# A change to a kernel

A Trainium2 kernel in raw Bass. Each change is traced through the code before it is run; then its result is given, and at the end why.

## The inputs

From the reference program:

~~~python
D_MODEL = 1024
BATCH = 1
SEQ = 512
DEPTH = 2
N_MIXERS = 2
N_A_LAYERS = (DEPTH + 1) // 2
N_B_LAYERS = DEPTH // 2
CONV_KERNEL = 31
POOL_WINDOWS = (2, 4, 8, 16)
N_POOL_GROUPS = len(POOL_WINDOWS)
POOL_GROUP_DIM = D_MODEL // N_POOL_GROUPS
D_FF = ((8 * D_MODEL // 3 + 127) // 128) * 128
FFN_CONV_KERNEL = 3
RMS_EPS = 1e-6
LN_EPS = 1e-5
kernel_name = "hybrid_conformerconv_msnpool_convffn"
_drawn_inputs = setup_inputs
def setup_inputs(seed: int = 0) -> dict:
    key = jax.random.key(seed)
    ks = jax.random.split(key, 24)
    f32 = jnp.float32
    D, G, Cg = D_MODEL, N_POOL_GROUPS, POOL_GROUP_DIM
    nrm = lambda k, shape, sc: jax.random.normal(k, shape, f32) * sc
    gain = lambda k, shape: 1.0 + 0.05 * jax.random.normal(k, shape, f32)
    return {
        "x": jax.random.normal(ks[0], (BATCH, SEQ, D), f32),
        "norm_mix": gain(ks[1], (DEPTH, D)),
        "norm_ffn": gain(ks[2], (DEPTH, D)),
        "conv_w_pw1": nrm(ks[3], (N_A_LAYERS, D, 2 * D), D ** -0.5),
        "conv_b_pw1": nrm(ks[4], (N_A_LAYERS, 2 * D), 0.02),
        "conv_w_dw": nrm(ks[5], (N_A_LAYERS, CONV_KERNEL, D), CONV_KERNEL ** -0.5),
        "conv_b_dw": nrm(ks[6], (N_A_LAYERS, D), 0.02),
        "conv_ln_g": gain(ks[7], (N_A_LAYERS, D)),
        "conv_ln_b": nrm(ks[8], (N_A_LAYERS, D), 0.02),
        "conv_w_pw2": nrm(ks[9], (N_A_LAYERS, D, D), D ** -0.5),
        "conv_b_pw2": nrm(ks[10], (N_A_LAYERS, D), 0.02),
        "pool_w": nrm(ks[11], (N_B_LAYERS, G, Cg, Cg), Cg ** -0.5),
        "pool_b": nrm(ks[12], (N_B_LAYERS, D), 0.02),
        "pool_scale": gain(ks[13], (N_B_LAYERS, D)),
        "ffn_w_up": nrm(ks[14], (DEPTH, D, 2 * D_FF), D ** -0.5),
        "ffn_w_dw": nrm(ks[15], (DEPTH, FFN_CONV_KERNEL, D_FF), FFN_CONV_KERNEL ** -0.5),
        "ffn_b_dw": nrm(ks[16], (DEPTH, D_FF), 0.02),
        "ffn_w_down": nrm(ks[17], (DEPTH, D_FF, D), D_FF ** -0.5),
        "final_norm": gain(ks[18], (D,)),
    }
def setup_inputs(seed=0):
    import zlib
    import numpy as np
    out = dict(_drawn_inputs(seed))
    spreads = {}
    factors = {'conv_b_pw1': 4.253,
     'conv_ln_b': 5.035,
     'conv_b_pw2': 3.193,
     'pool_b': 4.289,
     'ffn_b_dw': 4.644}
    for name, (base, spread) in spreads.items():
        noise = np.random.default_rng([zlib.crc32(name.encode()), seed]).standard_normal(out[name].shape)
        drawn = base * np.exp(spread * noise) if base else spread * noise
        out[name] = __import__('jax').numpy.asarray(drawn.astype(out[name].dtype))
    for name, factor in factors.items():
        out[name] = (out[name] * factor).astype(out[name].dtype)
    return out
~~~

## The kernel

This version passes the check below. Parts that the changes do not touch are left out, as marked.

~~~python
import concourse.bass as bass
from concourse import mybir
from contextlib import ExitStack
P = 128
D = 1024
T = 512
FF = 2816
KD = D // P
KF = FF // P
UNIT = 8 * 2 * P
HALF = UNIT // 2
DOWN_K = KF // 2
DOWN_UNIT = DOWN_K * P
POOL_UNIT = 2 * 2 * 2 * P
TAPS = 31
PAD = TAPS - 1
WINDOWS = (2, 4, 8, 16)
GROUP = D // len(WINDOWS)
BLOCKS = T // P
HT = T // 2
BAND = 3 * P
START = 16
BAND_COLS = len(WINDOWS) * (BAND + START)
RMS_EPS = 1e-6
# ... lines 25 to 35 stand in the diff
M_UP[1] = M_POOL + 1
M_DOWN[1] = M_UP[1] + UP_STEPS
DRAINED_PW1, DRAINED_UP = 0, (PW1_STEPS, PW1_STEPS + UP_STEPS)
X_PW2, X_DOWN, X_POOL = 0, (KD, 3 * KD), 2 * KD
H_IN, H_PW2, H_DOWN, H_POOL = 0, KD, 2 * KD, 3 * KD
Q_IN, Q_PW2, Q_DOWN, Q_POOL = 0, KD, (2 * KD, 4 * KD), 3 * KD
S_IN, S_PW2, S_DOWN, S_POOL = 0, KD + 1, (2 * (KD + 1), 4 * (KD + 1)), 3 * (KD + 1)
# ... lines 43 to 65 stand in the diff
    ctx = ExitStack()
    with ctx:
        at = [nc.sbuf_base]
        def place(name, shape, dt, offset=None):
            size = 4
            for n in shape[1:]:
                size *= n
            size = (size + 31) // 32 * 32
            if offset is None:
                offset = at[0]
                at[0] += size
            return nc.alloc_sbuf_tensor_at(name, shape, dt, offset=offset)
        at[0] = (at[0] + 31) // 32 * 32
        par = place("par", [P, N_COLS], f32)
        ident = place("ident", [P, P], f32)
        ones = place("ones", [P, P], f32)
        mean_w = place("mean_w", [P, P], f32)
# ... lines 83 to 91 left out
        U_HI = at[0]
# ... lines 93 to 95 left out
        H_HI = at[0]
        h_hi = place("h_hi", [P, KD, T], f32r)
        H_LO = at[0]
        h_lo = place("h_lo", [P, KD, T], f32r)
        w_raw = [place(f"w_raw{s}", [P, UNIT], f32) for s in range(2)]
        w_hi = [place(f"w_hi{s}", [P, UNIT], f32r) for s in range(2)]
        w_lo = [place(f"w_lo{s}", [P, UNIT], f32r) for s in range(2)]
        rms = place("rms", [P, T], f32)
        sumsq = place("sumsq", [P, T], f32)
        sq = place("sq", [P, 2, T], f32)
        ACT_IN = at[0]
        act_in = place("act_in", [P, 2, 2 + T], f32)
        y = place("y", [P, 2, T], f32)
# ... lines 109 to 129 stand in the diff
        band = place("band", [P, BAND_COLS], f32r, ACT_IN)
        map_hi = place("map_hi", [P, BLOCKS, D], f32r, U_HI)
        map_lo = place("map_lo", [P, BLOCKS, D], f32r, U_HI + BLOCKS * D * 4)
        pool_sq = place("pool_sq", [P, KD, T], f32, U_HI + 2 * BLOCKS * D * 4)
        out_sb = place("out_sb", [P, KD, T], f32, U_HI)
        bank = [ctx.enter_context(nc.psum_tensor(f"bank{b}", [P, T], f32)) for b in range(8)]
        def sem(name):
            return ctx.enter_context(nc.semaphore(name))
        def sems(name, n=2):
# ... lines 139 to 148 stand in the diff
        stat_mm, root_done, rms_ready = sem("stat_mm"), sem("root_done"), sem("rms_ready")
        tok_root, tok_factor = sem("tok_root"), sem("tok_factor")
# ... lines 151 to 162 stand in the diff
        tap2_done, tap1_done, conv3_done = sems("tap2_done"), sems("tap1_done"), sems("conv3_done")
        silu_done, act_scaled = sems("silu_done"), sems("act_scaled")
        u_rounded, u_split = sems("u_rounded"), sems("u_split")
        band_loaded, band_rounded, pool_vecs = sem("band_loaded"), sem("band_rounded"), sem("pool_vecs")
        shifted = sem("shifted")
        map_mm, map_rounded, map_split = sem("map_mm"), sem("map_rounded"), sem("map_split")
        window_mm, start_scaled, start_added = sem("window_mm"), sem("start_scaled"), sem("start_added")
        half_mm, half_updated, half_squared = sem("half_mm"), sem("half_updated"), sem("half_squared")
        half_stat, half_root, half_factor, half_spread = sem("half_stat"), sem("half_root"), sem("half_factor"), sem("half_spread")
        out_ready = sem("out_ready")
        def col(name, i, n=1):
            return par[:, bass.ds(COL[name] + i, n)]
        def flat(ap):
            return ap.rearrange("p a t -> p (a t)")
        def chunk(tensor, c):
# ... lines 178 to 183 stand in the diff
        @block.sync
        def _(sp):
            sp.dma_start(par[:, :], vecs).then_inc(par_loaded, 16)
            sp.dma_start(x_res[:, 0:2, :], x_in[:, 0:2, :]).then_inc(x_loaded[0], 16)
            def load_step(source, first, m, columns):
                for s in range(2):
                    sp.wait_ge(w_split[s], m)
                    sp.dma_start(w_raw[s][:, 0:columns], source[first + s]).then_inc(raw_loaded[s], 16)
            sp.dma_start(w_raw[0][:, 0:HALF], w_pw1[0][:, 0:HALF]).then_inc(half_loaded, 16)
            sp.dma_start(w_raw[0][:, HALF:UNIT], w_pw1[0][:, HALF:UNIT]).then_inc(raw_loaded[0], 16)
            for q in range(1, 4):
# ... lines 195 to 202 stand in the diff
                if layer == 1:
                    for t in range(2):
                        sp.wait_ge(u_split[t], UP_STEPS)
                    sp.dma_start(band_raw[:, :], band_in).then_inc(band_loaded, 16)
                    load_step(w_pool, 0, M_POOL, POOL_UNIT)
                with sp.Fori(0, UP_STEPS) as i:
                    load_step(w_up, 2 * i + 2 * UP_STEPS * layer, M_UP[layer] + i, UNIT)
                with sp.Fori(0, DOWN_STEPS) as e:
                    load_step(w_down, 2 * e + 2 * DOWN_STEPS * layer, M_DOWN[layer] + e, DOWN_UNIT)
            for h in range(2):
                for c in range(KD):
                    sp.wait_ge(out_ready, KD * h + c + 1)
                    sp.dma_start(out[:, c, h * HT:(h + 1) * HT], out_sb[:, c, h * HT:(h + 1) * HT]).then_inc(out_stored, 16)
            sp.wait_ge(out_stored, 16 * 2 * KD)
        @block.gpsimd
        def _(pool):
            nc.gpsimd.memset(ones[:, :], 1.0).then_inc(consts_set, 1)
            nc.gpsimd.memset(mean_w[:, :], 1.0 / D).then_inc(consts_set, 1)
            nc.gpsimd.memset(eps[:, 0:1], RMS_EPS).then_inc(consts_set, 1)
# ... lines 222 to 233 stand in the diff
                act.wait_ge(raw_loaded[s], 16 * (m + 1))
                act.wait_ge(unit_done[s], m)
                nc.scalar.activation(w_hi[s][:, 0:columns], w_raw[s][:, 0:columns], ACT.Copy).then_inc(w_rounded[s], 1)
            def round_x(c, norm, s_index, t):
                act.wait_ge(summed, s_index)
                nc.scalar.activation(sq[:, t, :], chunk(x_res, c), ACT.Square).then_inc(squared, 1)
                if norm is not None:
                    nc.scalar.activation(chunk(h_hi, c), chunk(x_res, c), ACT.Copy, scale=col(norm, c)).then_inc(h_rounded, 1)
# ... lines 242 to 248 left out
            for c in range(KD):
                act.wait_ge(x_loaded[c // 2], 16)
                nc.scalar.activation(h_hi[:, c, :], x_res[:, c, :], ACT.Copy, scale=col("mix0", c)).then_inc(h_rounded, 1)
                if c == 1:
                    act.wait_ge(half_loaded, 16)
                    nc.scalar.activation(w_hi[0][:, 0:HALF], w_raw[0][:, 0:HALF], ACT.Copy).then_inc(half_rounded, 1)
                    act.wait_ge(raw_loaded[0], 16)
                    nc.scalar.activation(w_hi[0][:, HALF:UNIT], w_raw[0][:, HALF:UNIT], ACT.Copy).then_inc(w_rounded[0], 1)
                if c >= 2:
                    square_in(c - 2)
            act.wait_ge(raw_loaded[1], 16)
# ... lines 260 to 266 stand in the diff
                nc.scalar.activation(warm[:, :], eps[:, 0:1], ACT.Sqrt)
            def root_by_token(n, offset):
                nc.scalar.activation(root_tok[:, :], bank[BANK_SUM][:, 0:BLOCKS], ACT.Sqrt, scale=1.0 / D, bias=eps[:, offset:offset + 1]).then_inc(tok_root, 1)
# ... lines 270 to 306 stand in the diff
                nc.scalar.activation(dev_sq[:, c, :], conv_out[:, c, :], ACT.Square).then_inc(dev_squared, 1)
            act.wait_ge(dev_summed, 1)
            root_by_token(0, 1)
            nc.scalar.activation(warm[:, :], eps[:, 0:1], ACT.Silu)
            for c in range(KD):
                act.wait_ge(normed, c + 1)
                nc.scalar.activation(conv_out[:, c, :], conv_out[:, c, :], ACT.Silu, scale=col("ln_g", c), bias=col("ln_b", c)).then_inc(swished, 1)
# ... lines 314 to 324 left out
            def up_step(layer, i, columns, first=False):
# ... lines 326 to 329 left out
                for t in range(2):
                    act.wait_ge(drained[t], f + i + 1)
                    w = COL["ffn_dw"] + 4 * (layer * KF + t) + 8 * i
                    nc.scalar.activation(y[:, t, :], act_in[:, t, 2:2 + T], ACT.Identity,
                                         scale=par[:, bass.ds(w + 2, 1)], bias=par[:, bass.ds(w + 3, 1)]).then_inc(tap2_done[t], 1)
# ... lines 335 to 397 left out
        def _(dve):
            V = nc.vector
            def split_unit(s, m, columns):
                dve.wait_ge(w_rounded[s], m + 1)
                V.tensor_tensor(w_lo[s][:, 0:columns], w_raw[s][:, 0:columns], as_f32(w_hi[s][:, 0:columns]), SUB).then_inc(w_split[s], 1)
# ... lines 403 to 417 left out
            for c in range(KD):
                dve.wait_ge(x_loaded[c // 2], 16)
                dve.wait_ge(h_rounded, H_IN + c + 1)
                V.scalar_tensor_tensor(h_lo[:, c, :], x_res[:, c, :], col("mix0", c), as_f32(h_hi[:, c, :]), MUL, SUB).then_inc(h_split, 1)
                if c == 1:
                    dve.wait_ge(half_rounded, 1)
                    V.tensor_tensor(w_lo[0][:, 0:HALF], w_raw[0][:, 0:HALF], as_f32(w_hi[0][:, 0:HALF]), SUB).then_inc(half_split, 1)
                    dve.wait_ge(w_rounded[0], 1)
                    V.tensor_tensor(w_lo[0][:, HALF:UNIT], w_raw[0][:, HALF:UNIT], as_f32(w_hi[0][:, HALF:UNIT]), SUB).then_inc(w_split[0], 1)
            split_unit(1, M_PW1, UNIT)
            for c in range(KD):
# ... lines 429 to 437 stand in the diff
                V.reciprocal(root_tok[:, :], root_tok[:, :]).then_inc(tok_factor, 1)
            dve.wait_ge(consts_set, CONSTS)
            dve.wait_ge(ident_loaded, 16)
# ... lines 441 to 497 stand in the diff
            clear_sums()
            spread_factors(0)
            dve.wait_ge(spread_mm, 1)
            def split_v(c):
                dve.wait_ge(v_rounded, c + 1)
                V.tensor_tensor(v_lo[:, c, :], conv_out[:, c, :], as_f32(v_hi[:, c, :]), SUB).then_inc(v_split, 1)
            for c in range(KD):
                V.tensor_tensor(conv_out[:, c, :], conv_out[:, c, :], bank[BANK_SUM][:, :], MUL).then_inc(normed, 1)
# ... lines 506 to 514 left out
                        V.scalar_tensor_tensor(x_res[:, c, :], bank[2 * s + t][:, :], col("b_pw2", c), x_res[:, c, :], ADD, ADD).then_inc(x_updated, 1)
# ... lines 516 to 557 left out
            for layer in range(DEPTH):
                if layer == 1:
# ... lines 560 to 574 left out
                    for c in range(KD):
                        w = WINDOWS[c // 2]
                        src, gain = bank[BANKS_WINDOW[c]], pool_gain[:, c:c + 1]
# ... lines 578 to 619 left out
        def _(pe):
            M = nc.tensor
            def three_passes(dst, s, w_at, hi, lo, start, stop):
                a, b = w_hi[s][:, w_at:w_at + P], w_lo[s][:, w_at:w_at + P]
                M.matmul(dst, a, hi, start=start, stop=False)
                M.matmul(dst, a, lo, start=False, stop=False)
                return M.matmul(dst, b, hi, start=False, stop=stop)
            def unit(s, m, hi, lo, before=None, whole=True):
                if whole:
                    pe.wait_ge(w_split[s], m + 1)
                for k in range(KD):
                    if before:
                        before(k)
                    for t in range(2):
                        last = three_passes(bank[2 * s + t][:, :], s, (2 * k + t) * P, hi[:, k, :], lo[:, k, :], k == 0, k == KD - 1)
                last.then_inc(unit_done[s], 1)
            def wait_drained(banks, count):
                for b in banks:
                    pe.wait_ge(drained[b], count)
            def sum_channels(n):
                pe.wait_ge(summed, (KD + 1) * (n + 1))
                M.matmul(bank[BANK_SUM][:, :], ones[:, :], sumsq[:, :], start=True, stop=True).then_inc(stat_mm, 1)
            def h_chunks(first, at_once):
                def before(k):
                    if k == 0 or k >= at_once:
                        pe.wait_ge(h_split, first + max(k + 1, at_once))
                return before
            def v_chunks(first):
# ... lines 648 to 676 stand in the diff
                return last
            def spread_blocks(dst, factors, blocks):
                for j in blocks:
                    last = M.matmul(dst[:, j * P:(j + 1) * P], factors[:, j:j + 1].broadcast_to([P, P]), ident[:, :], start=True, stop=True, skip_group_check=True)
                return last
            def spread(n):
                pe.wait_ge(tok_factor, n + 1)
                spread_blocks(bank[BANK_SUM], root_tok, range(BLOCKS)).then_inc(spread_mm, 1)
# ... lines 685 to 687 left out
            def first_chunks(k):
# ... lines 689 to 691 left out
                if k == KD // 2:
                    pe.wait_ge(w_split[0], M_PW1 + 1)
            def first_norm(k):
                if k == 4:
                    sum_channels(0)
            def second_norm(k):
                if k == 5:
                    pe.wait_ge(summed, (KD + 1) * 4)
# ... lines 700 to 711 stand in the diff
            for i in range(PW1_STEPS):
                for s in range(2):
# ... lines 714 to 725 stand in the diff
                sum_by_token(dev_sq[:, 2 * pair, :], start=pair == 0, stop=False)
            for c in (KD - 2, KD - 1):
                pe.wait_ge(dev_squared, c + 1)
                last = sum_by_token(dev_sq[:, c, :], start=False, stop=c == KD - 1)
            last.then_inc(dev_summed, 1)
# ... lines 731 to 744 left out
            def stat_half(h):
                dst = bank[BANKS_LAST[h][1]]
                pe.wait_ge(half_squared, h + 1)
                for b in range(2):
                    at_block = slice((2 * h + b) * P, (2 * h + b + 1) * P)
                    M.matmul(dst[:, b:b + 1], sumsq[:, at_block], ones[:, 0:1], start=b == 0, stop=False, skip_group_check=True)
                    last = M.matmul(dst[:, b:b + 1], sq[:, 1, at_block], ones[:, 0:1], start=False, stop=True, skip_group_check=True)
# ... lines 752 to 755 left out
            def last_half(h):
                dst, at_half = bank[BANKS_LAST[h][0]][:, h * HT:(h + 1) * HT], slice(h * HT, (h + 1) * HT)
                if h == 0:
                    pe.wait_ge(x_updated, X_DOWN[1] + KD - 2)
                for s in range(2):
                    pe.wait_ge(w_split[s], M_DOWN[1] + KD)
                    for k in range(DOWN_K):
                        kk = s * DOWN_K + k
                        last = three_passes(dst, s, k * P, u_hi[:, kk, at_half], u_lo[:, kk, at_half], kk == 0, kk == KF - 1)
# ... lines 765 to 770 left out
            def down_step(layer, j, tiles=2):
                for t in range(tiles):
# ... lines 773 to 775 left out
                    for s in range(2):
# ... lines 777 to 779 left out
                        for k in range(DOWN_K):
                            kk = s * DOWN_K + k
                            last = three_passes(bank[t][:, :], s, k * P, u_hi[:, kk, :], u_lo[:, kk, :], kk == 0, kk == KF - 1)
                        last.then_inc(unit_done[s], 1)
            for layer in range(DEPTH):
                if layer == 1:
                    for group in range(len(WINDOWS)):
                        slot = group // 2
# ... lines 788 to 793 left out
                        for j in range(BLOCKS):
                            for k in range(2):
                                c, at_w = 2 * group + k, ((group % 2) * 2 + k) * GROUP
                                tok_hi, tok_lo = h_hi[:, c, j * P:(j + 1) * P], h_lo[:, c, j * P:(j + 1) * P]
                                hi, lo = w_hi[slot][:, at_w:at_w + GROUP], w_lo[slot][:, at_w:at_w + GROUP]
                                first = M.matmul(map_bank(group, j), tok_hi, hi, start=k == 0, stop=False)
# ... lines 800 to 802 left out
                                last = M.matmul(map_bank(group, j), tok_lo, hi, start=False, stop=k == 1)
# ... lines 804 to 808 left out
                    for c in range(KD):
                        group, dst = c // 2, bank[BANKS_WINDOW[c]]
# ... lines 811 to 816 left out
                        parts = [m[:, j, c * P:(c + 1) * P] for j in range(BLOCKS) for m in (map_hi, map_lo)]
# ... lines 818 to 824 left out
                        for n in range(2):
                            last = M.matmul(dst[:, 0:START], parts[n], band[:, at_start:at_start + START], start=False, stop=n == 1, skip_group_check=True)
# ... lines 827 to 842 left out
def _columns(v):
    return v.reshape(-1, P).T
def _bands():
    import numpy as np
    token, position = np.arange(P)[:, None], np.arange(2 * P)[None, :]
    bands = [np.concatenate([np.zeros((P, P)), ((position >= token) & (position < token + w)) - w * (position == token)], axis=1) for w in WINDOWS]
    starts = [(position == token)[:, :START] * np.maximum(w - 1 - token, 0) for w in WINDOWS]
    return np.concatenate(bands + starts, axis=1).astype(np.float32)
def kernel(**inputs):
    import numpy as np
# ... lines 853 to 864 stand in the diff
    up = a["ffn_w_up"].reshape(DEPTH, KD, P, 2, UP_STEPS, 2 * P).transpose(0, 4, 3, 2, 1, 5).reshape(DEPTH * 2 * UP_STEPS, P, UNIT)
    down = a["ffn_w_down"].reshape(DEPTH, 2, DOWN_K, P, DOWN_STEPS, P).transpose(0, 4, 1, 3, 2, 5).reshape(DEPTH * 2 * DOWN_STEPS, P, DOWN_UNIT)
    pool = a["pool_w"][0].reshape(2, 2, 2, P, 2 * P).transpose(0, 3, 1, 2, 4).reshape(2, P, POOL_UNIT)
    arrays = {
        "x": a["x"][0].reshape(T, KD, P).transpose(2, 1, 0),
# ... lines 870 to 876 stand in the diff
    args = [nc.dram_tensor(k, v.shape, mybir.dt.float32, kind="ExternalInput").ap() for k, v in arrays.items()]
    out = nc.dram_tensor("out", (P, KD, T), mybir.dt.float32, kind="ExternalOutput").ap()
    build(nc, *args, out)
    r = run_bass_kernel_spmd(nc, [arrays], core_ids=[0])
    return np.ascontiguousarray(r.results[0]["out"].transpose(2, 1, 0).reshape(1, T, D))
~~~

## The check

Each version is built for the chip and then run in the instruction-level simulator with its race detector on. The run must end, and the outputs must be finite and agree with the reference within bounds. A version can fail by a data race, a semaphore race, a deadlock, NaN or inf, wrong values, a read of memory that it has not written, or a refusal by the build. The simulator fills memory that was never written with NaN and refuses most reads of bytes that still belong to an earlier tile.

## Change 1, to the kernel above

~~~diff
--- before.py
+++ after.py
@@ -25,11 +25,13 @@
 LN_EPS = 1e-5
 DEPTH = 2
 PW1_STEPS = 4
+CONV_UNITS = 8
 PW2_STEPS = 2
 UP_STEPS = KF // 2
 DOWN_STEPS = KD
 M_PW1 = 0
-M_PW2 = M_PW1 + PW1_STEPS
+M_CONV = M_PW1 + PW1_STEPS
+M_PW2 = M_CONV + CONV_UNITS // 4
 M_UP = [M_PW2 + PW2_STEPS, 0]
 M_DOWN = [M_UP[0] + UP_STEPS, 0]
 M_POOL = M_DOWN[0] + DOWN_STEPS
@@ -43,23 +45,23 @@
 COL = {}
 _at = 0
 for _name, _n in [("mix0", KD), ("mix1", KD), ("ffn0", KD), ("ffn1", KD), ("final", KD), ("b_pw1", 2 * KD),
-                  ("b_dw", KD), ("ln_g", KD), ("ln_b", KD), ("b_pw2", KD), ("pool_b", KD), ("pool_s", KD),
-                  ("w_dw", KD * TAPS), ("ffn_dw", DEPTH * KF * 4)]:
+                  ("b_dw", KD // 2), ("b_conv", CONV_UNITS), ("ln_g", KD), ("ln_b", KD), ("b_pw2", KD), ("pool_b", KD), ("pool_s", KD),
+                  ("w_dw", KD // 2 * TAPS), ("ffn_dw", DEPTH * KF * 4)]:
     COL[_name] = _at
     _at += _n
 N_COLS = _at
-PE_TAPS = [12, 12, 12, 15]
-DIAG_TAPS = [12, 12]
-EXTRA_TAPS = PE_TAPS[3] - DIAG_TAPS[1]
-SPLIT_TAPS = 26
-EARLY_TAPS = 22
+SHIFTS = (TAPS + 1) // 2
+HALF_CH = P // 2
+EVEN = (PAD + T) // 2
+EVEN_PITCH = EVEN + 1
+CONV_SLOT = (2, 0, 1, 3)
 BANK_SUM, BANK_MEAN = 4, 7
 BANK_IDLE = 3
 BANKS_LAST = [(1, 4, 5), (2, 6, 7)]
-BANKS_CONV = [(5, 6), (5, 6), (5, 6), (0, 1)]
+BANKS_ACC, BANKS_VAL = (4, 5), (6, 7)
 BANKS_MAP = [(2, 3), (5, 6), (7, 0), (2, 3)]
 BANKS_WINDOW = (4, 1, 5, 6, 7, 4, 5, 6)
-def build(nc, x_in, vecs, ident_in, band_in, w_pw1, w_pw2, w_up, w_down, w_pool, out):
+def build(nc, x_in, vecs, ident_in, band_in, w_pw1, w_conv, w_pw2, w_up, w_down, w_pool, out):
     f32, f32r = mybir.dt.float32, mybir.dt.float32r
     ALU, ACT = mybir.AluOpType, mybir.ActivationFunctionType
     MUL, ADD, SUB = ALU.mult, ALU.add, ALU.subtract
@@ -109,21 +111,16 @@
         v_hi, v_lo = u_lo[:, 0:KD, :], u_lo[:, KD:2 * KD, :]
         conv_out = place("conv_out", [P, KD, T], f32, U_HI)
         o = U_HI + KD * T * 4
-        glu = place("glu", [P, 2, PAD + T], f32, o)
-        glu_hi = place("glu_hi", [P, 4, PAD + T], f32r, o + 4352)
-        glu_lo = place("glu_lo", [P, 4, PAD + T], f32r, o + 4352 + 8704)
-        val, gate = y, act_in[:, :, 2:2 + T]
-        o_taps = o + 5 * 4352
-        tap_hi = place("tap_hi", [P, KD * TAPS], f32r, o_taps)
-        tap_lo = place("tap_lo", [P, KD * TAPS], f32r, o_taps + 1024)
-        o_diag = [o_taps + 2048, o_taps + 2048 + 4 * DIAG_TAPS[0] * P * 4]
-        diag_hi = [[place(f"diag_hi{q}{t}", [P, DIAG_TAPS[q], P], f32r, o_diag[q] + t * DIAG_TAPS[q] * P * 4)
-                    for t in range(2)] for q in range(2)]
-        diag_lo = [[place(f"diag_lo{q}{t}", [P, DIAG_TAPS[q], P], f32r, o_diag[q] + (2 + t) * DIAG_TAPS[q] * P * 4)
-                    for t in range(2)] for q in range(2)]
-        assert o_diag[1] + 4 * DIAG_TAPS[1] * P * 4 <= U_HI + 2 * KF * T * 4
-        extra_hi, extra_lo = [[place(f"extra_{part}{t}", [P, EXTRA_TAPS, P], f32r, H_LO + (2 * n + t) * EXTRA_TAPS * P * 4)
-                               for t in range(2)] for n, part in enumerate(("hi", "lo"))]
+        glu = place("glu", [P, 4, PAD + T + 2], f32, o)
+        glu_last = place("glu_last", [P, 2, PAD + T + 2], f32, o + 8704)
+        even_hi = place("even_hi", [P, 12, EVEN_PITCH], f32r, o + 13056)
+        even_lo = place("even_lo", [P, 12, EVEN_PITCH], f32r, o + 2 * 13056)
+        gate = act_in[:, :, 2:2 + T]
+        o += 3 * 13056
+        w_raw += [place("w_raw2", [P, UNIT], f32, o), place("w_raw3", [P, UNIT], f32, H_LO)]
+        w_hi += [place("w_hi2", [P, UNIT], f32r, o + 8192), place("w_hi3", [P, UNIT], f32r, H_HI)]
+        w_lo += [place("w_lo2", [P, UNIT], f32r, o + 16384), place("w_lo3", [P, UNIT], f32r, H_HI + 8192)]
+        assert o + 24576 <= U_HI + 2 * KF * T * 4
         dev_sq = place("dev_sq", [P, KD, T], f32, H_HI)
         in_sq = place("in_sq", [P, KD, T], f32, U_HI)
         band_raw = place("band_raw", [P, BAND_COLS], f32, ACT_IN)
@@ -139,10 +136,10 @@
             return [sem(f"{name}{i}") for i in range(n)]
         par_loaded, ident_loaded, out_stored = sem("par_loaded"), sem("ident_loaded"), sem("out_stored")
         x_loaded = sems("x_loaded", 4)
-        raw_loaded = sems("raw_loaded")
-        w_rounded = sems("w_rounded")
-        w_split = sems("w_split")
-        unit_done = sems("unit_done")
+        raw_loaded = sems("raw_loaded", 4)
+        w_rounded = sems("w_rounded", 4)
+        w_split = sems("w_split", 4)
+        unit_done = sems("unit_done", 4)
         drained = sems("drained", 4)
         x_updated, h_rounded, h_split = sem("x_updated"), sem("h_rounded"), sem("h_split")
         squared, summed = sem("squared"), sem("summed")
@@ -151,12 +148,9 @@
         spread_mm, spread_read = sem("spread_mm"), sem("spread_read")
         half_loaded, half_rounded, half_split = sem("half_loaded"), sem("half_rounded"), sem("half_split")
         consts_set, memory_cleared = sem("consts_set"), sem("memory_cleared")
-        taps_split, tap_rounded = sem("taps_split"), sem("tap_rounded")
-        diag_ready = sems("diag_ready")
         gate_ready, glu_done = sems("gate_ready"), sems("glu_done")
-        glu_rounded, glu_split = sems("glu_rounded"), sems("glu_split")
-        tap_step = sems("tap_step")
-        conv_mm, conv_drained = sems("conv_mm"), sem("conv_drained")
+        even_rounded, even_split, even_crossed = sem("even_rounded"), sem("even_split"), sem("even_crossed")
+        tap_step, even_drained = sems("tap_step"), sem("even_drained")
         mean_mm, centred = sem("mean_mm"), sem("centred")
         dev_squared, dev_paired, dev_summed = sem("dev_squared"), sem("dev_paired"), sem("dev_summed")
         normed, swished, v_rounded, v_split = sem("normed"), sem("swished"), sem("v_rounded"), sem("v_split")
@@ -178,6 +172,8 @@
             return flat(tensor[:, bass.ds(c, 1), :])
         def as_f32(ap):
             return ap.bitcast(f32)
+        def by_parity(ap):
+            return ap[:, 0:2 * EVEN].rearrange("p (j q) -> p q j", q=2)
         def map_bank(group, j):
             return bank[BANKS_MAP[group][j // 2]][:, (j % 2) * GROUP:(j % 2 + 1) * GROUP]
         block = ctx.enter_context(nc.Block())
@@ -195,8 +191,23 @@
                 sp.dma_start(x_res[:, 2 * q:2 * q + 2, :], x_in[:, 2 * q:2 * q + 2, :]).then_inc(x_loaded[q], 16)
             sp.dma_start(w_raw[1][:, :], w_pw1[1]).then_inc(raw_loaded[1], 16)
             sp.dma_start(ident[:, :], ident_in).then_inc(ident_loaded, 16)
-            with sp.Fori(1, PW1_STEPS) as i:
-                load_step(w_pw1, 2 * i, M_PW1 + i, UNIT)
+            def load_conv(u):
+                s, m = CONV_SLOT[u % 4], u // 4 + (0 if CONV_SLOT[u % 4] >= 2 else M_CONV)
+                if m:
+                    sp.wait_ge(w_split[s], m)
+                sp.dma_start(w_raw[s][:, :], w_conv[u]).then_inc(raw_loaded[s], 16)
+            load_step(w_pw1, 2, M_PW1 + 1, UNIT)
+            load_conv(0)
+            load_step(w_pw1, 4, M_PW1 + 2, UNIT)
+            load_conv(4)
+            load_step(w_pw1, 6, M_PW1 + 3, UNIT)
+            load_conv(1)
+            load_conv(2)
+            load_conv(5)
+            sp.wait_ge(unit_done[1], M_PW1 + PW1_STEPS)
+            load_conv(3)
+            load_conv(6)
+            load_conv(7)
             with sp.Fori(0, PW2_STEPS) as i:
                 load_step(w_pw2, 2 * i, M_PW2 + i, UNIT)
             for layer in range(DEPTH):
@@ -222,12 +233,45 @@
             nc.gpsimd.memset(eps[:, 1:2], LN_EPS).then_inc(consts_set, 1)
             nc.gpsimd.memset(act_in[:, :, 0:2], 0.0).then_inc(consts_set, 1)
             nc.gpsimd.memset(glu[:, :, 0:PAD], 0.0).then_inc(consts_set, 1)
+            nc.gpsimd.memset(glu_last[:, :, 0:PAD], 0.0).then_inc(consts_set, 1)
             for t in range(max(WINDOWS) - 1):
                 nc.gpsimd.memset(inv_count[:, t:t + 1], 1.0 / (t + 1)).then_inc(consts_set, 1)
+            def split(s, m):
+                pool.wait_ge(w_rounded[s], m + 1)
+                nc.gpsimd.tensor_tensor(w_lo[s][:, :], w_raw[s][:, :], as_f32(w_hi[s][:, :]), SUB).then_inc(w_split[s], 1)
+            def split_even(n, s, m):
+                pool.wait_ge(w_split[s], m)
+                pool.wait_ge(even_rounded, 4 * n + 4)
+                for half in range(2):
+                    if n or half:
+                        pool.wait_ge(even_split, 2 * n + half)
+                    ch, at_even = slice(half * HALF_CH, (half + 1) * HALF_CH), slice(3 * n + half, 3 * n + half + 2)
+                    nc.gpsimd.tensor_tensor(even_lo[ch, at_even, 0:EVEN], by_parity(glu_last[ch, n % 2, :]), as_f32(even_hi[ch, at_even, 0:EVEN]), SUB).then_inc(even_split, 1)
+            for m in (M_PW1 + 1, M_PW1 + 2, M_PW1 + 3):
+                for s in range(2):
+                    split(s, m)
+                    if (m, s) == (M_PW1 + 1, 1):
+                        split(CONV_SLOT[0], 0)
+            split_even(0, 1, M_PW1 + PW1_STEPS)
+            split_even(1, 1, M_PW1 + PW1_STEPS)
+            pool.wait_ge(even_split, 4)
+            split(CONV_SLOT[1], M_CONV)
+            split(CONV_SLOT[2], M_CONV)
+            split(CONV_SLOT[3], 0)
+            split_even(2, CONV_SLOT[3], 1)
+            pool.wait_ge(even_split, 6)
+            split(CONV_SLOT[0], 1)
+            split_even(3, CONV_SLOT[0], 2)
+            pool.wait_ge(even_split, 8)
+            split(CONV_SLOT[1], M_CONV + 1)
+            split(CONV_SLOT[2], M_CONV + 1)
+            split(CONV_SLOT[3], 1)
+            for s in range(2):
+                split(s, M_PW2)
             for pair in range(PW1_STEPS - 1):
                 pool.wait_ge(dev_squared, 2 * pair + 2)
                 nc.gpsimd.tensor_tensor(dev_sq[:, 2 * pair, :], dev_sq[:, 2 * pair, :], dev_sq[:, 2 * pair + 1, :], ADD).then_inc(dev_paired, 1)
-        CONSTS = 6 + max(WINDOWS) - 1
+        CONSTS = 7 + max(WINDOWS) - 1
         @block.scalar
         def _(act):
             def round_unit(s, m, columns):
@@ -260,7 +304,6 @@
             nc.scalar.activation(w_hi[1][:, :], w_raw[1][:, :], ACT.Copy).then_inc(w_rounded[1], 1)
             square_in(KD - 2)
             square_in(KD - 1)
-            nc.scalar.activation(tap_hi[:, :], par[:, COL["w_dw"]:COL["w_dw"] + KD * TAPS], ACT.Copy).then_inc(tap_rounded, 1)
             round_unit(0, M_PW1 + 1, UNIT)
             root(0)
             def touch_root():
@@ -270,37 +313,67 @@
             def read_spread(n, dst):
                 act.wait_ge(spread_mm, n + 1)
                 nc.scalar.activation(dst[:, :], bank[BANK_SUM][:, :], ACT.Copy).then_inc(spread_read, 1)
-            def diagonals(i, t):
-                if i == 0 and t == 0:
-                    act.wait_ge(ident_loaded, 16)
-                    act.wait_ge(taps_split, 1)
-                if i >= 2:
-                    act.wait_ge(conv_mm[t], i - 1)
-                for k in range(DIAG_TAPS[i % 2]):
-                    w = (2 * i + t) * TAPS + k
-                    nc.scalar.activation(diag_hi[i % 2][t][:, k, :], ident[:, :], ACT.Copy, scale=as_f32(tap_hi[:, w:w + 1])).then_inc(diag_ready[t], 1)
-                    nc.scalar.activation(diag_lo[i % 2][t][:, k, :], ident[:, :], ACT.Copy, scale=as_f32(tap_lo[:, w:w + 1])).then_inc(diag_ready[t], 1)
-            for i in range(PW1_STEPS):
+            def sigmoid(i):
                 for t in range(2):
                     act.wait_ge(drained[2 + t], DRAINED_PW1 + i + 1)
                     nc.scalar.activation(gate[:, t, :], gate[:, t, :], ACT.Sigmoid, bias=col("b_pw1", KD + 2 * i + t)).then_inc(gate_ready[t], 1)
-                if i:
-                    round_unit(0, M_PW1 + i + 1, UNIT)
-                round_unit(1, M_PW1 + i + 1, UNIT)
-                if i == PW1_STEPS - 1:
-                    for t in range(2):
-                        for k in range(EXTRA_TAPS):
-                            w = (2 * i + t) * TAPS + DIAG_TAPS[i % 2] + k
-                            nc.scalar.activation(extra_hi[t][:, k, :], ident[:, :], ACT.Copy, scale=as_f32(tap_hi[:, w:w + 1])).then_inc(diag_ready[t], 1)
-                            nc.scalar.activation(extra_lo[t][:, k, :], ident[:, :], ACT.Copy, scale=as_f32(tap_lo[:, w:w + 1])).then_inc(diag_ready[t], 1)
-                for t in range(2):
-                    act.wait_ge(glu_done[t], i + 1)
-                    if i >= 2:
-                        act.wait_ge(conv_mm[t], i - 1)
-                    nc.scalar.activation(glu_hi[:, 2 * (i % 2) + t, :], glu[:, t, :], ACT.Copy).then_inc(glu_rounded[t], 1)
-                for pair in ((0,), (1, 2), (3,), ())[i]:
-                    for t in range(2):
-                        diagonals(pair, t)
+            def round_even(n):
+                act.wait_ge(glu_done[n % 2], 3 + n // 2)
+                for half in range(2):
+                    ch, other = slice(half * HALF_CH, (half + 1) * HALF_CH), slice((1 - half) * HALF_CH, (2 - half) * HALF_CH)
+                    parts = by_parity(glu_last[ch, n % 2, :])
+                    nc.scalar.activation(even_hi[ch, 3 * n + half:3 * n + half + 2, 0:EVEN], parts, ACT.Copy).then_inc(even_rounded, 1)
+                    nc.scalar.activation(even_hi[other, 3 * n + 2 * half, 0:EVEN], parts[:, 1 - half, :], ACT.Copy).then_inc(even_rounded, 1)
+            def cross_even(n):
+                act.wait_ge(even_split, 2 * n + 2)
+                for half in range(2):
+                    ch, other = slice(half * HALF_CH, (half + 1) * HALF_CH), slice((1 - half) * HALF_CH, (2 - half) * HALF_CH)
+                    nc.scalar.activation(even_lo[other, 3 * n + 2 * half, 0:EVEN], as_f32(even_lo[ch, 3 * n + 1, 0:EVEN]), ACT.Copy).then_inc(even_crossed, 1)
+            def drain_conv(u):
+                n, g, s = u // 2, u % 2, CONV_SLOT[u % 4]
+                act.wait_ge(unit_done[s], u // 4 + 1 + (0 if s >= 2 else M_CONV))
+                for p in range(2):
+                    rows = slice(p * HALF_CH, (p + 1) * HALF_CH)
+                    bias = par[rows, COL["b_conv"] + u:COL["b_conv"] + u + 1]
+                    nc.scalar.activation(conv_out[g * HALF_CH:(g + 1) * HALF_CH, KD // 2 + n, p:T:2], bank[u % 4][rows, 0:T // 2], ACT.Identity, bias=bias).then_inc(even_drained, 1)
+            def round_first(s):
+                act.wait_ge(raw_loaded[s], 16)
+                nc.scalar.activation(w_hi[s][:, :], w_raw[s][:, :], ACT.Copy).then_inc(w_rounded[s], 1)
+            sigmoid(0)
+            round_unit(1, M_PW1 + 1, UNIT)
+            round_first(CONV_SLOT[0])
+            round_unit(0, M_PW1 + 2, UNIT)
+            round_unit(1, M_PW1 + 2, UNIT)
+            sigmoid(1)
+            round_unit(0, M_PW1 + 3, UNIT)
+            round_unit(1, M_PW1 + 3, UNIT)
+            sigmoid(2)
+            round_even(0)
+            round_even(1)
+            round_unit(CONV_SLOT[1], M_CONV, UNIT)
+            cross_even(0)
+            cross_even(1)
+            round_unit(CONV_SLOT[2], M_CONV, UNIT)
+            sigmoid(3)
+            round_first(CONV_SLOT[3])
+            round_unit(CONV_SLOT[0], 1, UNIT)
+            drain_conv(0)
+            round_even(2)
+            round_even(3)
+            drain_conv(1)
+            round_unit(CONV_SLOT[1], M_CONV + 1, UNIT)
+            cross_even(2)
+            drain_conv(2)
+            round_unit(CONV_SLOT[2], M_CONV + 1, UNIT)
+            cross_even(3)
+            drain_conv(3)
+            round_unit(CONV_SLOT[3], 1, UNIT)
+            drain_conv(4)
+            drain_conv(5)
+            round_unit(0, M_PW2, UNIT)
+            drain_conv(6)
+            round_unit(1, M_PW2, UNIT)
+            drain_conv(7)
             touch_root()
             for c in range(KD):
                 act.wait_ge(centred, c + 1)
@@ -429,9 +502,6 @@
                 dve.wait_ge(squared, Q_IN + c + 1)
                 dve.wait_ge(summed, S_IN + c + 1)
                 V.tensor_tensor(sumsq[:, :], sumsq[:, :], in_sq[:, c, :], ADD).then_inc(summed, 1)
-            dve.wait_ge(tap_rounded, 1)
-            V.tensor_tensor(tap_lo[:, :], par[:, COL["w_dw"]:COL["w_dw"] + KD * TAPS], as_f32(tap_hi[:, :]), SUB).then_inc(taps_split, 1)
-            split_unit(0, M_PW1 + 1, UNIT)
             inverse(0)
             def spread_factors(n):
                 dve.wait_ge(tok_root, n + 1)
@@ -441,57 +511,58 @@
             V.tensor_tensor(pool_shift[:, :], col("pool_b", 0, KD), col("pool_s", 0, KD), MUL).then_inc(pool_vecs, 1)
             for group, w in enumerate(WINDOWS):
                 V.tensor_scalar(pool_gain[:, 2 * group:2 * group + 2], col("pool_s", 2 * group, 2), 1.0 / w, None, MUL).then_inc(pool_vecs, 1)
-            steps_before = [sum(TAPS - n for n in PE_TAPS[:i]) for i in range(PW1_STEPS)]
             def taps(i, first=0, last=TAPS):
-                for k in range(max(first, PE_TAPS[i]), last):
+                for k in range(first, last):
                     for t in range(2):
-                        c = 2 * i + t
-                        src, w = glu[:, t, k:k + T], col("w_dw", c * TAPS + k)
-                        if k == PE_TAPS[i]:
-                            V.tensor_scalar(conv_out[:, c, :], src, w, col("b_dw", c), MUL, ADD).then_inc(tap_step[t], 1)
+                        c, acc = 2 * i + t, bank[BANKS_ACC[t]][:, :]
+                        src, w = glu[:, c, k:k + T], col("w_dw", c * TAPS + k)
+                        if k:
+                            dve.wait_ge(tap_step[t], TAPS * i + k)
+                            V.scalar_tensor_tensor(acc if k < TAPS - 1 else conv_out[:, c, :], src, w, acc, MUL, ADD).then_inc(tap_step[t], 1)
                         else:
-                            dve.wait_ge(tap_step[t], steps_before[i] + k - PE_TAPS[i])
-                            V.scalar_tensor_tensor(conv_out[:, c, :], src, w, conv_out[:, c, :], MUL, ADD).then_inc(tap_step[t], 1)
-            def conv_sum(i):
-                for t in range(2):
-                    dve.wait_ge(tap_step[t], steps_before[i] + TAPS - PE_TAPS[i])
-                    dve.wait_ge(conv_mm[t], i + 1)
-                    V.tensor_tensor(conv_out[:, 2 * i + t, :], bank[BANKS_CONV[i][t]][:, :], conv_out[:, 2 * i + t, :], ADD).then_inc(conv_drained, 1)
-            def drain_pair(i):
-                for b, dst in ((2, gate), (0, val)) if i else ((0, val), (2, gate)):
-                    for t in range(2):
-                        dve.wait_ge(unit_done[b // 2], M_PW1 + i + 1)
-                        V.tensor_tensor(dst[:, t, :], bank[b + t][:, :], rms[:, :], MUL).then_inc(drained[b + t], 1)
-            for i in range(PW1_STEPS):
-                if i == 1:
-                    taps(0, last=EARLY_TAPS)
-                    drain_pair(1)
-                    taps(0, first=EARLY_TAPS, last=SPLIT_TAPS)
-                    for s in range(2):
-                        split_unit(s, M_PW1 + 2, UNIT)
-                    taps(0, first=SPLIT_TAPS)
-                elif i:
-                    taps(i - 1, last=EARLY_TAPS)
-                    conv_sum(i - 2)
-                    taps(i - 1, first=EARLY_TAPS)
-                if i != 1:
-                    drain_pair(i)
+                            dve.wait_ge(glu_done[t], i + 1)
+                            if i:
+                                dve.wait_ge(tap_step[t], TAPS * i)
+                            V.tensor_scalar(acc, src, w, col("b_dw", c), MUL, ADD).then_inc(tap_step[t], 1)
+            def drain_val(i):
+                for t in range(2):
+                    dve.wait_ge(unit_done[0], M_PW1 + i + 1)
+                    V.tensor_tensor(bank[BANKS_VAL[t]][:, :], bank[t][:, :], rms[:, :], MUL).then_inc(drained[t], 1)
+            def drain_gate(i):
+                for t in range(2):
+                    dve.wait_ge(unit_done[1], M_PW1 + i + 1)
+                    V.tensor_tensor(gate[:, t, :], bank[2 + t][:, :], rms[:, :], MUL).then_inc(drained[2 + t], 1)
+            def multiply(i):
                 for t in range(2):
                     dve.wait_ge(gate_ready[t], i + 1)
                     dve.wait_ge(drained[t], DRAINED_PW1 + i + 1)
-                    if i:
-                        dve.wait_ge(tap_step[t], steps_before[i - 1] + TAPS - PE_TAPS[i - 1])
-                    V.scalar_tensor_tensor(glu[:, t, PAD:PAD + T], val[:, t, :], col("b_pw1", 2 * i + t), gate[:, t, :], ADD, MUL).then_inc(glu_done[t], 1)
-                for s in ((1,), (), (0, 1), (0, 1))[i]:
-                    split_unit(s, M_PW1 + i + 1, UNIT)
-                for t in range(2):
-                    dve.wait_ge(glu_rounded[t], i + 1)
-                    slot = 2 * (i % 2) + t
-                    V.tensor_tensor(glu_lo[:, slot, :], glu[:, t, :], as_f32(glu_hi[:, slot, :]), SUB).then_inc(glu_split[t], 1)
-            taps(PW1_STEPS - 1, last=EARLY_TAPS)
-            conv_sum(PW1_STEPS - 2)
-            taps(PW1_STEPS - 1, first=EARLY_TAPS)
-            conv_sum(PW1_STEPS - 1)
+                    if i == PW1_STEPS - 1:
+                        dve.wait_ge(even_rounded, 4 * (t + 1))
+                        dve.wait_ge(even_split, 2 * (t + 1))
+                    dst = glu[:, 2 * i + t, PAD:PAD + T] if i < 2 else glu_last[:, t, PAD:PAD + T]
+                    V.scalar_tensor_tensor(dst, bank[BANKS_VAL[t]][:, :], col("b_pw1", 2 * i + t), gate[:, t, :], ADD, MUL).then_inc(glu_done[t], 1)
+            drain_val(0)
+            drain_gate(0)
+            multiply(0)
+            taps(0, 0, 8)
+            drain_val(1)
+            taps(0, 8, 13)
+            drain_gate(1)
+            taps(0, 13, 15)
+            multiply(1)
+            taps(0, 15, 20)
+            drain_val(2)
+            taps(0, 20, 25)
+            drain_gate(2)
+            taps(0, 25, 27)
+            multiply(2)
+            taps(0, 27)
+            drain_val(3)
+            taps(1, 0, 6)
+            drain_gate(3)
+            taps(1, 6, 8)
+            multiply(3)
+            taps(1, 8)
             dve.wait_ge(mean_mm, 1)
             for c in range(KD):
                 V.tensor_tensor(conv_out[:, c, :], conv_out[:, c, :], bank[BANK_MEAN][:, :], SUB).then_inc(centred, 1)
@@ -648,29 +719,22 @@
                 def before(k):
                     pe.wait_ge(v_split, first + k + 1)
                 return before
-            def tensor_taps(i):
-                n = PE_TAPS[i]
-                for t in range(2):
-                    pe.wait_ge(diag_ready[t], 2 * (sum(PE_TAPS[:i]) + DIAG_TAPS[i % 2]))
-                    pe.wait_ge(glu_split[t], i + 1)
-                    if 1 <= i < PW1_STEPS - 1:
-                        pe.wait_ge(conv_drained, 2 * (i - 1) + t + 1)
-                    for k in range(n):
-                        slot, dst = 2 * (i % 2) + t, bank[BANKS_CONV[i][t]][:, :]
-                        hi, lo = glu_hi[:, slot, k:k + T], glu_lo[:, slot, k:k + T]
-                        at_extra = k - DIAG_TAPS[i % 2]
-                        if at_extra == 0:
-                            pe.wait_ge(diag_ready[t], 2 * sum(PE_TAPS[:i + 1]))
-                        if at_extra < 0:
-                            tap, rest = diag_hi[i % 2][t][:, k, :], diag_lo[i % 2][t][:, k, :]
-                        else:
-                            tap, rest = extra_hi[t][:, at_extra, :], extra_lo[t][:, at_extra, :]
-                        M.matmul(dst, tap, hi, start=k == 0, stop=False)
-                        M.matmul(dst, tap, lo, start=False, stop=False)
-                        last = M.matmul(dst, rest, hi, start=False, stop=k == n - 1)
-                    last.then_inc(conv_mm[t], 1)
-                    if i == PW1_STEPS - 1 and t == 0:
-                        sum_for_mean(PW1_STEPS - 2)
+            def conv_unit(u):
+                n, g, s = u // 2, u % 2, CONV_SLOT[u % 4]
+                pe.wait_ge(even_rounded, 4 * n + 4)
+                pe.wait_ge(even_crossed, 2 * n + 2)
+                pe.wait_ge(w_split[s], u // 4 + 1 + (0 if s >= 2 else M_CONV))
+                if u >= 4:
+                    pe.wait_ge(even_drained, 2 * (u - 4) + 2)
+                elif u == 0:
+                    wait_drained((0, 1), DRAINED_PW1 + PW1_STEPS)
+                elif u == 2:
+                    wait_drained((2, 3), DRAINED_PW1 + PW1_STEPS)
+                dst = bank[u % 4][:, 0:T // 2]
+                for k in range(SHIFTS):
+                    hi, lo = (x[:, 3 * n + 2 * g, k:k + T // 2] for x in (even_hi, even_lo))
+                    last = three_passes(dst, s, k * P, hi, lo, k == 0, k == SHIFTS - 1)
+                last.then_inc(unit_done[s], 1)
             def sum_by_token(src, start, stop):
                 for j in range(BLOCKS):
                     last = M.matmul(bank[BANK_SUM][:, j:j + 1], src[:, j * P:(j + 1) * P], ones[:, 0:1], start=start and j == 0, stop=stop, skip_group_check=True)
@@ -700,12 +764,12 @@
                     sum_by_token(sumsq[:, :], start=True, stop=True).then_inc(stat_mm, 1)
                 if k == 7:
                     spread(1)
-            def sum_for_mean(i):
-                for c in (2 * i, 2 * i + 1):
-                    pe.wait_ge(conv_drained, c + 1)
-                    last = M.matmul(bank[BANK_MEAN][:, :], mean_w[:, :], conv_out[:, c, :], start=c == 0, stop=c == KD - 1)
-                if i == PW1_STEPS - 1:
-                    last.then_inc(mean_mm, 1)
+            def sum_for_mean(c, start=False, stop=False):
+                if c < KD // 2:
+                    pe.wait_ge(tap_step[c % 2], TAPS * (c // 2 + 1))
+                else:
+                    pe.wait_ge(even_drained, 4 * (c - KD // 2) + 4)
+                return M.matmul(bank[BANK_MEAN][:, :], mean_w[:, :], conv_out[:, c, :], start=start, stop=stop)
             pe.wait_ge(consts_set, CONSTS)
             pe.wait_ge(x_loaded[0], 16)
             keep_busy(13)
@@ -714,12 +778,19 @@
                     if i:
                         wait_drained((2 * s, 2 * s + 1), DRAINED_PW1 + i)
                     unit(s, M_PW1 + i, h_hi, h_lo, (first_chunks, first_norm)[s] if i == 0 else None, whole=i > 0 or s > 0)
-                if i >= 2:
-                    sum_for_mean(i - 2)
-                if i:
-                    tensor_taps(i - 1)
-            tensor_taps(PW1_STEPS - 1)
-            sum_for_mean(PW1_STEPS - 1)
+            for n in range(KD // 2):
+                conv_unit(2 * n)
+                conv_unit(2 * n + 1)
+                if n == 0:
+                    for t in range(2):
+                        pe.wait_ge(glu_done[t], PW1_STEPS)
+                    for t in range(2):
+                        sum_for_mean(t, start=t == 0)
+                else:
+                    sum_for_mean(KD // 2 + n - 1)
+            sum_for_mean(2)
+            sum_for_mean(3)
+            sum_for_mean(KD - 1, stop=True).then_inc(mean_mm, 1)
             keep_busy(8)
             for pair in range(PW1_STEPS - 1):
                 pe.wait_ge(dev_paired, pair + 1)
@@ -853,12 +924,24 @@
     import concourse.bacc as bacc
     from concourse.bass_utils import run_bass_kernel_spmd
     a = {k: np.asarray(v) for k, v in inputs.items()}
-    w_dw = a["conv_w_dw"][0].reshape(TAPS, KD, P).transpose(2, 1, 0).reshape(P, KD * TAPS)
+    dw = a["conv_w_dw"][0].reshape(TAPS, KD, 2, HALF_CH)
+    w_dw = dw[:, :KD // 2].reshape(TAPS, KD // 2, P).transpose(2, 1, 0).reshape(P, KD // 2 * TAPS)
+    w_conv = np.zeros((CONV_UNITS, 2, HALF_CH, SHIFTS, 2, HALF_CH), np.float32)
+    ch = np.arange(HALF_CH)
+    for u in range(CONV_UNITS):
+        for k in range(SHIFTS):
+            for q in range(2):
+                for p in range(2):
+                    if 0 <= 2 * k + q - p < TAPS:
+                        w_conv[u, q, ch, k, p, ch] = dw[2 * k + q - p, KD // 2 + u // 2, u % 2]
+    b_conv = a["conv_b_dw"][0][D // 2:].reshape(CONV_UNITS, HALF_CH)
+    b_conv = np.concatenate([b_conv, b_conv], axis=1).T
     ffn_dw = np.concatenate([a["ffn_w_dw"], a["ffn_b_dw"][:, None, :]], axis=1)
     ffn_dw = ffn_dw.reshape(DEPTH, 4, KF, P).transpose(3, 0, 2, 1).reshape(P, DEPTH * KF * 4)
     vecs = np.concatenate(
         [_columns(v) for v in (a["norm_mix"][0], a["norm_mix"][1], a["norm_ffn"][0], a["norm_ffn"][1], a["final_norm"],
-                               a["conv_b_pw1"][0], a["conv_b_dw"][0], a["conv_ln_g"][0], a["conv_ln_b"][0],
+                               a["conv_b_pw1"][0], a["conv_b_dw"][0][:D // 2])] + [b_conv] +
+        [_columns(v) for v in (a["conv_ln_g"][0], a["conv_ln_b"][0],
                                a["conv_b_pw2"][0], a["pool_b"][0], a["pool_scale"][0])] + [w_dw, ffn_dw], axis=1)
     pw1 = a["conv_w_pw1"][0].reshape(KD, P, 2, PW1_STEPS, 2 * P).transpose(3, 2, 1, 0, 4).reshape(2 * PW1_STEPS, P, UNIT)
     pw2 = a["conv_w_pw2"][0].reshape(KD, P, 2 * PW2_STEPS, 2 * P).transpose(2, 1, 0, 3).reshape(2 * PW2_STEPS, P, UNIT)
@@ -870,7 +953,7 @@
         "vecs": vecs,
         "ident": np.eye(P, dtype=np.float32),
         "band": _bands(),
-        "w_pw1": pw1, "w_pw2": pw2, "w_up": up, "w_down": down, "w_pool": pool,
+        "w_pw1": pw1, "w_conv": w_conv.reshape(CONV_UNITS, P, UNIT), "w_pw2": pw2, "w_up": up, "w_down": down, "w_pool": pool,
     }
     arrays = {k: np.ascontiguousarray(v) for k, v in arrays.items()}
     nc = bacc.Bacc("TRN2", target_bir_lowering=False, num_devices=1)
~~~

### Trace

1. The diff in order.
- Constants: `CONV_UNITS = 8`, `M_CONV = 4`, `M_PW2 = 6`. `b_dw` takes 4 columns, `b_conv` 8 and `w_dw` 4*31 = 124. `EVEN = 271`, pitch 272, `CONV_SLOT = (2, 0, 1, 3)`, banks ACC (4,5) and VAL (6,7).
- SBUF: `glu` has 4 chunks; `glu_last`, `even_hi`, `even_lo` and weight slots 2 and 3 are new.
- Semaphores: weight semaphores grow to four; `even_*` replace the diagonal and conv ones.
- SP: unrolled loads with `load_conv`. Pool: weight splits and `split_even`. ACT: `round_even`, `cross_even`, `drain_conv`. DVE: taps for chunks 0..3 in PSUM. PE: `conv_unit` and a reordered mean.
- Host: `w_conv`, `b_conv`, reordered `vecs`.

2. Layout, relative to `U_HI`. `conv_out` is 0..16384, `glu` (4*544*4 = 8704) ends at 25088, `glu_last` at 29440, `even_hi` (12*272*4 = 13056) at 42496, `even_lo` at 55552. Slot 2's three buffers of 8192 end at 80128, below 2*22*512*4 = 90112. `w_hi3` and `w_lo3` fill the 16384 bytes of `h_hi`; `w_raw3` is the first half of `h_lo`. Is `h_hi` still read when slot 3 is filled? `sp.wait_ge(unit_done[1], M_PW1 + PW1_STEPS)` precedes `load_conv(3)`, and unit (s=1, i=3) is the last reader of both. The fill of `w_hi3` waits on that load, and `w_lo3` on the rounding. That line closes it.

3. Convolution algebra. Output 2j+p needs glu position 2(j+k)+q, so the tap is 2k+q-p. The host stores that for taps 0..30. At k=0, q=0, p=1 the tap is -1 and stays zero; at k=15, q=1, p=0 it is 31 and stays zero. Rows are (q, ch) and columns k*128 + p*64 + ch, which matches `w_at = k * P`. The last read is k=15, columns 15..270, within the 271 written. `by_parity` reads positions 0..541, all from the pad memset or `multiply`.

4. Does each even slot hold the right halves? For half 0, channels 0:64 fill slot 3n with even positions and 3n+1 with odd; `parts[:, 1 - half, :]` puts odd positions into rows 64:128 of slot 3n. For half 1, rows 64:128 of 3n+1 and 3n+2 get even and odd, and rows 0:64 of 3n+2 get even. `cross_even` copies low parts from slot 3n+1 to the same targets. PE reads `3 * n + 2 * g`, so q equals the row half in both. The drain writes rows g*64.. at `p:T:2`, 256 elements, with `b_conv` duplicated over both row halves. The values agree.

5. `vecs` order: b_dw 4 columns, b_conv 8, then ln_g, ln_b, b_pw2, pool_b, pool_s, w_dw 124, ffn_dw. It matches `COL`. `CONSTS = 7 + 15 = 22`: ones, mean_w, two eps, act_in, glu, glu_last and 15 counts.

6. Weight counters. Slot 0 carries m=0..3 for pw1, 4 and 5 for u=1 and 5, and 6 and 7 for PW2. Slot 1 has u=2 and 6 at the same counts. Slot 2 has u=0 and 4 at m=0,1; slot 3 has u=3 and 7. `load_conv(5)` waits `w_split[0] >= 5`, PE unit 5 waits 6, `drain_conv(5)` waits `unit_done[0] >= 6`, and `round_unit(0, 6)` waits `raw_loaded[0] >= 112`: seven loads. Can two loads of one slot be in flight together? Only the two halves of slot 0's first load, on separate semaphores; each reload waits for the split of the previous one, so 16 increments are complete.

7. DVE increments `w_split[0]` first and Pool next. Could Pool overtake? `split(0, 1)` needs `w_rounded[0] >= 2`, whose load waited `w_split[0] >= 1`. It is ordered. `w_lo` reuse is covered because `round_unit` waits `unit_done[s] >= m` before the rounding Pool waits for.

8. Deadlock walk. ACT: `sigmoid(0)` needs `drain_gate(0)`. `round_unit(0, 2)` needs Pool's `split(0, 1)` and PE unit (0,1), which needs `drain_val(0)`. `round_unit(0, 3)` needs SP past `load_conv(4)`, which waits `w_split[2] >= 1`; Pool gives it after `split(1, 1)`. `round_even(0)` and `(1)` need `multiply(2)`, which needs `sigmoid(2)`, earlier on ACT. `round_unit(0, 4)` needs `unit_done[0] >= 4`, behind `drain_val(2)`, already issued by DVE. `cross_even(0)` and `(1)` need Pool's `even_split` 2 and 4, which need only `even_rounded` 8 and earlier splits.

9. Late half of the walk. `sigmoid(3)` needs `drain_gate(3)`, behind `taps(1, 0, 6)`. `round_first(3)` needs SP past `load_conv(5)`, that is `split(0, 4)`, whose rounding is earlier on ACT. `round_unit(2, 1)` needs conv unit 0: `even_crossed` 2, drained 4, `w_split[2]` 1, all available. `round_even(2)` needs `multiply(3)`, which waits `even_rounded` 4/8, `even_split` 2/4 and gate 4: available. `cross_even(2)` needs Pool through `split(3, 0)` and `split_even(2, ...)` with `even_rounded` 12. `drain_conv(2)` needs PE past `sum_for_mean(0)`, `(1)`, which need `tap_step` 31 and `glu_done` 4. `cross_even(3)` needs `split(2, 1)` and `even_rounded` 16, both earlier. Units 4..7 need `w_split` 2, 6, 6, 2 and `even_drained` 2, 4, 6, 8. No cycle appears.

10. PSUM. Bank 4 held the channel sums; DVE takes it as ACC after `inverse(0)`, which depends on ACT's root read. Bank 7 is VAL and MEAN: does the mean start over a live value? PE waits `glu_done[t] >= 4` for both t before `start=t == 0`, so `multiply(3)` has read bank 7. Conv banks 0,1 wait drained 4 at u=0, banks 2,3 at u=2, and u>=4 waits `2 * (u - 4) + 2`. Chunk order in the mean is 0,1,4,5,6,2,3,7: one start, one stop, every chunk once. Chunk 7 waits `even_drained` 16, so banks 0..3 are also clear before `keep_busy(8)`.

11. DVE chains. At i=1, k=0 the wait is `tap_step >= 31`; at k=15 it is 46; k=30 waits 61 and writes `conv_out`, and PE waits 62. Each step has its wait, as a same-engine read-after-write needs by the Trainium skill's VectorE page. Operand legality: each DVE instruction has at most one PSUM tensor input (the skill's PSUM page), and all writes there are fp32. Pool touches only SBUF, on the same start rows for both inputs.

12. Overwriting `glu_last` in `multiply(3)`: readers are ACT (4 increments per n) and Pool (2 per n), both waited for. `cross_even` reads only `even_lo`. Its targets are disjoint from Pool's writes, and PE's `even_crossed >= 2n+2` implies the matching splits. `in_sq` shares `conv_out`; its last DVE reads precede every `glu_done`, hence every ACT drain.

13. ACT reads rows 0:64 and writes 64:128, and the reverse. Starts are 0 or 64; the Trainium skill does not state a ban on differing input and output starts, so the build could only object by a rule unseen here. What `memory_cleared` covers and the later PW2 splits stand in left-out lines; `split(s, M_PW2)` replaces the removed i=3 split exactly once per slot.

14. Weighing. No fault was found in counts, layout, values or banks. The riskiest new access is the reuse of `h_hi`/`h_lo` as slot 3, closed by `sp.wait_ge(unit_done[1], M_PW1 + PW1_STEPS)`; next is bank 7 shared by VAL and MEAN, closed by the `glu_done` waits. What risk remains is a build rule on Pool's f32r outputs or the row-shifting activations. The forecast is that the version passes.

Verdict before the run: it passes the check (chance of passing: 82 in 100).

### Result

The version passed the check.

## Why change 1 passed

A near version failed with a data race:

~~~text
RaceCondition: Serialization hazard (Pool instruction with Q7 core 4 reading SBUF partitions 64-79 then Pool instruction with Q7 core 0 reading SBUF partitions 64-79): the earlier instruction is Pool instruction #34 and engine Pool is only synchronized with Pool instructions through #32 when the current instruction issues; two Q7 cores both reading, or both writing, the same 16 SBUF partitions at the same time can corrupt data and hang the Pool engine (seen on trn2 hardware). Make the Pool engine wait for the earlier instruction's completion before it issues the current one.
Earlier instruction:
[cut]
~~~

From that version to this one:

~~~diff
--- before.py
+++ after.py
@@ -240,7 +240,10 @@
                 pool.wait_ge(w_rounded[s], m + 1)
                 nc.gpsimd.tensor_tensor(w_lo[s][:, :], w_raw[s][:, :], as_f32(w_hi[s][:, :]), SUB).then_inc(w_split[s], 1)
-            def split_even(n):
+            def split_even(n, s, m):
+                pool.wait_ge(w_split[s], m)
                 pool.wait_ge(even_rounded, 4 * n + 4)
                 for half in range(2):
+                    if n or half:
+                        pool.wait_ge(even_split, 2 * n + half)
                     ch, at_even = slice(half * HALF_CH, (half + 1) * HALF_CH), slice(3 * n + half, 3 * n + half + 2)
                     nc.gpsimd.tensor_tensor(even_lo[ch, at_even, 0:EVEN], by_parity(glu_last[ch, n % 2, :]), as_f32(even_hi[ch, at_even, 0:EVEN]), SUB).then_inc(even_split, 1)
@@ -250,12 +253,15 @@
                     if (m, s) == (M_PW1 + 1, 1):
                         split(CONV_SLOT[0], 0)
-            for n in range(2):
-                split_even(n)
+            split_even(0, 1, M_PW1 + PW1_STEPS)
+            split_even(1, 1, M_PW1 + PW1_STEPS)
+            pool.wait_ge(even_split, 4)
             split(CONV_SLOT[1], M_CONV)
             split(CONV_SLOT[2], M_CONV)
             split(CONV_SLOT[3], 0)
-            split_even(2)
+            split_even(2, CONV_SLOT[3], 1)
+            pool.wait_ge(even_split, 6)
             split(CONV_SLOT[0], 1)
-            split_even(3)
+            split_even(3, CONV_SLOT[0], 2)
+            pool.wait_ge(even_split, 8)
             split(CONV_SLOT[1], M_CONV + 1)
             split(CONV_SLOT[2], M_CONV + 1)
@@ -516,4 +522,6 @@
                         else:
                             dve.wait_ge(glu_done[t], i + 1)
+                            if i:
+                                dve.wait_ge(tap_step[t], TAPS * i)
                             V.tensor_scalar(acc, src, w, col("b_dw", c), MUL, ADD).then_inc(tap_step[t], 1)
             def drain_val(i):
@@ -777,4 +785,5 @@
                     for t in range(2):
                         pe.wait_ge(glu_done[t], PW1_STEPS)
+                    for t in range(2):
                         sum_for_mean(t, start=t == 0)
                 else:
~~~

The easiest place to break was the Pool queue. In a Pool compute instruction, cores count from the operand's start partition. A full `split` starts at 0, so core 4 reads partitions 64-79; the `half` 1 call of `split_even` starts at 64, so core 0 reads them. The message gives the rule: two Q7 cores must not both read, or both write, the same 16 partitions at once. The Trainium skill's GPSIMD page adds that consecutive Pool instructions are no barrier between cores.

`pool.wait_ge(w_split[s], m)` makes the preceding full split complete: counts 4 on slot 1, 1 on slot 3, 2 on slot 2. Between halves, `pool.wait_ge(even_split, 2 * n + half)` waits for the previous half. Before the next full split, `pool.wait_ge(even_split, 4)`, then 6 and 8, order the reverse case.

The near version had only `even_rounded` before the halves. Its message, core 4 then core 0 on 64-79, with Pool instruction #34 unwaited and synchronization only through #32, fits a full split followed by a `half` 1 call, likely the first such place; the pair is not named. ACT's `even_rounded` counts do not prove that the full split just before the halves has completed. The diff also adds a DVE wait on `tap_step[t]` and makes PE wait for both `glu_done` semaphores before the first mean matmul; the message concerns neither. That hazard is real on trn2; neither version's run on a chip is shown.

The trace in hindsight. The forecast was right. The counts in steps 6 to 10 and the `tap_step` waits in step 11 hold on recount. The trace missed the deciding risk, though: step 11 tests Pool only with "on the same start rows for both inputs" and never compares the cores of a full split with those of the `half` 1 call. Step 14 then ranks slot 3 and bank 7 as riskiest. The pass settles the build doubts of steps 13 and 14 on f32r Pool outputs and row-shifting activations, not their behaviour on a chip. Step 10's release of bank 4 through `inverse(0)`, and step 13's remarks on `memory_cleared` and later PW2 splits, rest on left-out lines.

To carry over. When Pool compute instructions with different start partitions are added to one queue, map each operand's partitions to Q7 cores from its own start, and look for a wait on Pool's own completion wherever a different core touches the same 16 partitions.
